# Gated MLP, two squared-ReLU MLPs and windowed attention with layer norms

A Trainium2 kernel in Tile, and a series of changes to it. Each change is traced through the code, then its result is given.

The kernel runs a gated block, an MLP, windowed attention with sinks and a second MLP over 256 tokens of width 2048. `Weights` streams 4 KiB-per-partition weight tiles by DMA into `w_raw`, and ScalarE and VectorE split each into `w_hi` and `w_lo`. `rows_product` and `cols_product` accumulate three products of high and low parts in PSUM tiles of tag "mm", while `gate`, `norm_transposed` and the steps of `attention` use tag "aux". Residuals, normalisation statistics and softmax run on VectorE and ScalarE, and GpSimd computes `rstd` and the masks. Tile orders readers and writers with semaphores, and `bufs` limits how many tiles of a tag are live.

## The inputs

The reference program's inputs, by name, type and shape:

~~~text
x: float32 [1, 256, 2048]
a_w_in: float32 [1, 2048, 4096]
a_b_in: float32 [1, 4096]
a_ln_v_g: float32 [1, 2048]
a_ln_v_b: float32 [1, 2048]
a_w_s: float32 [1, 8, 128, 128]
a_b_s: float32 [1, 8, 128]
a_w_out: float32 [1, 2048, 2048]
kv_w: float32 [2048, 512]
kv_b: float32 [512]
b_w_q: float32 [1, 2048, 2048]
b_b_q: float32 [1, 2048]
b_sinks: float32 [1, 32]
b_w_o: float32 [1, 2048, 2048]
mlp_w_up: float32 [2, 2048, 8192]
mlp_w_down: float32 [2, 8192, 2048]
ln_g: float32 [2, 2, 2048]
ln_b: float32 [2, 2, 2048]
~~~

## The kernel

This version passes the check below.

~~~python
from contextlib import ExitStack
import numpy as np
import concourse.bass as bass
import concourse.tile as tile
from concourse import mybir
from concourse._compat import with_exitstack
from concourse.masks import make_identity
F32 = mybir.dt.float32
F32R = mybir.dt.float32r
AF = mybir.ActivationFunctionType
ALU = mybir.AluOpType
AX = mybir.AxisListType
P = 128
S = 256
NT = S // P
D = 2048
NK = D // P
DFF = 4 * D
NFC = DFF // D
HD = 64
NQH = D // HD
NKV = 4
QPK = NQH // NKV
NG = 8
ALPHA = 4.0 ** 0.25
EPS = 1e-5
NEG = -3.0e38
TILE = 1024
RAW_AHEAD = 3
SPLIT_AHEAD = 3
class Weights:
    def __init__(self, nc, pool, tiles):
        self.nc, self.pool, self.tiles = nc, pool, tiles
        self.raw, self.parts = {}, {}
        self.n_raw = self.n_split = self.n_used = 0
    def ahead(self, n_raw, n_split):
        nc = self.nc
        while self.n_split < min(n_split, len(self.tiles)):
            self._load(self.n_split + 1)
            raw = self.raw.pop(self.n_split)
            hi = self.pool.tile([P, TILE], F32R, tag="w_hi", bufs=SPLIT_AHEAD + 1, name="w_hi")
            lo = self.pool.tile([P, TILE], F32R, tag="w_lo", bufs=SPLIT_AHEAD + 1, name="w_lo")
            nc.scalar.copy(out=hi, in_=raw)
            nc.vector.tensor_tensor(out=lo, in0=raw, in1=hi.bitcast(F32), op=ALU.subtract)
            self.parts[self.n_split] = (hi, lo)
            self.n_split += 1
        self._load(n_raw)
    def _load(self, n):
        while self.n_raw < min(n, len(self.tiles)):
            raw = self.pool.tile([P, TILE], F32, tag="w_raw", bufs=RAW_AHEAD + 1, name="w_raw")
            self.nc.sync.dma_start(out=raw, in_=self.tiles[self.n_raw])
            self.raw[self.n_raw] = raw
            self.n_raw += 1
    def get(self):
        n = self.n_used
        self.n_used += 1
        self.ahead(n + 1 + RAW_AHEAD, n + 1 + SPLIT_AHEAD)
        return self.parts.pop(n)
@with_exitstack
def trunk(ctx: ExitStack, tc: tile.TileContext, t, out):
    nc = tc.nc
    const = ctx.enter_context(tc.tile_pool(name="const", bufs=1))
    wpool = ctx.enter_context(tc.tile_pool(name="wpool", bufs=1))
    big = ctx.enter_context(tc.tile_pool(name="big", bufs=1))
    bc = ctx.enter_context(tc.tile_pool(name="bc", bufs=2))
    work = ctx.enter_context(tc.tile_pool(name="work", bufs=2))
    small = ctx.enter_context(tc.tile_pool(name="small", bufs=2))
    psum = ctx.enter_context(tc.tile_pool(name="psum", bufs=2, space=bass.MemoryType.PSUM))
    def tiles_of(name):
        w = t[name]
        return [w[i] for i in range(w.shape[0])]
    weights = Weights(nc, wpool, [
        x for name in ("win_v", "win_u", "wout", "up0", "down0", "kv", "wq", "wo", "up1", "down1")
        for x in ([] if name.startswith("down") else
                  mlp_order(tiles_of(name), tiles_of("down" + name[2:])) if name.startswith("up") else
                  tiles_of(name))
    ])
    ident = const.tile([P, P], F32, name="ident")
    make_identity(nc, ident)
    half = const.tile([P, 1], F32, name="half")
    nc.gpsimd.memset(half, -0.5)
    def load_const(name, shape, eng=None):
        c = const.tile(shape, F32, name=f"c_{name}")
        (eng or nc.gpsimd).dma_start(out=c, in_=t[name])
        return c
    def load_wide(name):
        c = bc.tile([P, D], F32, tag="wide", name=f"b_{name}")
        nc.gpsimd.dma_start(out=c, in_=t[name].partition_broadcast(P))
        return c
    def split(dst_hi, dst_lo, src):
        nc.scalar.copy(out=dst_hi, in_=src)
        nc.vector.tensor_tensor(out=dst_lo, in0=src, in1=dst_hi.bitcast(F32), op=ALU.subtract)
    def rows_product(stat, fillers=None):
        ps = psum.tile([P, NT, 512], F32, tag="mm", name="ps_r")
        for i in range(NK // 2):
            hi, lo = weights.get()
            for j in range(2):
                k = 2 * i + j
                wh, wl = hi[:, j * 512:(j + 1) * 512], lo[:, j * 512:(j + 1) * 512]
                for tok in range(NT):
                    xh = stat[:, k, tok * P:(tok + 1) * P]
                    xl = stat[:, k, S + tok * P:S + (tok + 1) * P]
                    first, last = k == 0, k == NK - 1
                    nc.tensor.matmul(out=ps[:, tok, :], lhsT=xh, rhs=wh, start=first, stop=False)
                    nc.tensor.matmul(out=ps[:, tok, :], lhsT=xh, rhs=wl, start=False, stop=False)
                    nc.tensor.matmul(out=ps[:, tok, :], lhsT=xl, rhs=wh, start=False, stop=last)
            if fillers is not None:
                fillers(i)
        return ps
    def cols_product(stat, fillers=None):
        ps = psum.tile([P, 2, 2 * S], F32, tag="mm", name="ps_c")
        for i in range(NK // 4):
            hi, lo = weights.get()
            for j in range(4):
                k = 4 * i + j
                for b in range(2):
                    w = slice(j * 256 + b * P, j * 256 + (b + 1) * P)
                    first, last = k == 0, k == NK - 1
                    def high():
                        nc.tensor.matmul(out=ps[:, b, :], lhsT=hi[:, w], rhs=stat[:, k, :],
                                         start=first, stop=last)
                    def low():
                        nc.tensor.matmul(out=ps[:, b, 0:S], lhsT=lo[:, w], rhs=stat[:, k, 0:S],
                                         start=False, stop=False)
                    if last:
                        low()
                        high()
                    else:
                        high()
                        low()
            if fillers is not None:
                fillers(i)
        return ps
    def gather_halves(ps, bias=None):
        part = work.tile([P, 2, S], F32, tag="part", name="part")
        if bias is None:
            nc.scalar.copy(out=part, in_=ps[:, :, S:])
        else:
            for b in range(2):
                nc.scalar.activation(out=part[:, b, :], in_=ps[:, b, S:], func=AF.Identity,
                                     bias=bias[:, b:b + 1])
        full = work.tile([P, 2, S], F32, tag="full", name="full")
        nc.vector.tensor_tensor(out=full, in0=ps[:, :, 0:S], in1=part, op=ALU.add)
        return full
    def stats_tile():
        return small.tile([P, NT, 4, 6], F32, tag="stats", name="stats")
    def moments(stats, tok):
        mv = small.tile([P, 2], F32, tag="mv", bufs=4, name="mv")
        nc.vector.bn_aggr(out=mv, in_=stats[:, tok])
        ve = small.tile([P, 1], F32, tag="ve", bufs=4, name="ve")
        nc.vector.tensor_scalar(out=ve, in0=mv[:, 1:2], scalar1=EPS, scalar2=None, op0=ALU.add)
        rstd = small.tile([P, 1], F32, tag="rstd", bufs=4, name="rstd")
        nc.gpsimd.tensor_tensor(out=rstd, in0=ve, in1=half, op=ALU.pow)
        return mv[:, 0:1], rstd
    def norm_transposed(acc, stats, g, b, xT):
        ms = [moments(stats, tok) for tok in range(NT)]
        for q in range(4):
            pt = psum.tile([P, 4, S], F32, tag="aux", name="pt")
            for tok in range(NT):
                mu, rstd = ms[tok]
                a = acc[:, tok, q * 512:(q + 1) * 512]
                nc.vector.tensor_scalar(out=a, in0=a, scalar1=mu, scalar2=rstd,
                                        op0=ALU.subtract, op1=ALU.mult)
                for k in range(4):
                    nc.tensor.transpose(out=pt[:, k, tok * P:(tok + 1) * P],
                                        in_=a[:, k * P:(k + 1) * P], identity=ident)
            for h in range(2):
                f = work.tile([P, 2, S], F32, tag="full", name="f")
                for k in range(2):
                    kk = 4 * q + 2 * h + k
                    nc.vector.tensor_scalar(out=f[:, k, :], in0=pt[:, 2 * h + k, :],
                                            scalar1=g[:, kk:kk + 1], scalar2=b[:, kk:kk + 1],
                                            op0=ALU.mult, op1=ALU.add)
                kk = slice(4 * q + 2 * h, 4 * q + 2 * h + 2)
                split(xT[:, kk, 0:S], xT[:, kk, S:], f)
    def norm_rows(x, g, b):
        for q in range(4):
            s = slice(q * 512, (q + 1) * 512)
            wide = [P, NT, 512]
            nc.vector.tensor_tensor(out=x[:, :, s], in0=x[:, :, s],
                                    in1=g[:, s].unsqueeze(1).to_broadcast(wide), op=ALU.mult)
            nc.vector.tensor_tensor(out=x[:, :, s], in0=x[:, :, s],
                                    in1=b[:, s].unsqueeze(1).to_broadcast(wide), op=ALU.add)
    def residual(acc, ps, n, stats, scale):
        s = slice(n * 512, (n + 1) * 512)
        for tok in range(NT):
            nc.vector.scalar_tensor_tensor(out=acc[:, tok, s], in0=acc[:, tok, s], scalar=scale,
                                           in1=ps[:, tok, :], op0=ALU.mult, op1=ALU.add)
            if stats is not None:
                nc.vector.bn_stats(out=stats[:, tok, n, :], in_=acc[:, tok, s])
    def mlp(x, xT, g0, b0):
        stats = stats_tile()
        for fc in range(NFC):
            hT = big.tile([P, NK, 2 * S], F32R, tag="hT", name="hT")
            for c in range(NK // 2):
                ps = cols_product(xT)
                full = gather_halves(ps)
                nc.vector.scalar_tensor_tensor(out=full, in0=full, scalar=0.0, in1=full,
                                               op0=ALU.max, op1=ALU.mult)
                split(hT[:, 2 * c:2 * c + 2, 0:S], hT[:, 2 * c:2 * c + 2, S:], full)
                if fc == 0 and c == 1:
                    norm_rows(x, g0, b0)
            for n in range(4):
                ps = rows_product(hT)
                residual(x, ps, n, stats if fc == NFC - 1 else None, ALPHA if fc == 0 else 1.0)
        return stats
    x = big.tile([P, NT, D], F32, tag="xa", name="x")
    xT = big.tile([P, NK, 2 * S], F32R, tag="xT", name="xT")
    ln_c = load_const("ln_c", [P, 6, NK])
    with tc.tile_pool(name="gating", bufs=1) as gp:
        raw = gp.tile([P, NK, S], F32, tag="uT", name="raw")
        for q in range(8):
            s = slice(2 * q, 2 * q + 2)
            (nc.scalar if q % 2 else nc.gpsimd).dma_start(out=raw[:, s, :], in_=t["xT"][:, s, :])
            if q == 0:
                weights.ahead(2, 1)
            split(xT[:, s, 0:S], xT[:, s, S:], raw[:, s, :])
        bv = []
        for n in range(4):
            bv.append(gp.tile([P, 512], F32, tag="bv", bufs=2, name="bv"))
            nc.gpsimd.dma_start(out=bv[n], in_=t["b_in_v"][:, n * 512:(n + 1) * 512].partition_broadcast(P))
        lnv_g = load_wide("lnv_g")
        lnv_b = load_wide("lnv_b")
        bu = gp.tile([P, NK], F32, name="bu")
        nc.gpsimd.dma_start(out=bu, in_=t["b_in_u"])
        bs = gp.tile([P, NG * P], F32, name="bs")
        nc.gpsimd.dma_start(out=bs, in_=t["b_s"].partition_broadcast(P))
        wsT = gp.tile([P, NG, P], F32, name="wsT")
        nc.gpsimd.dma_start(out=wsT, in_=t["w_sT"])
        nc.gpsimd.affine_select(out=wsT, in_=wsT, compare_op=ALU.is_ge, fill=0.0, base=0,
                                pattern=[[0, NG], [1, P]], channel_multiplier=-1)
        nc.gpsimd.dma_start(out=x, in_=t["x"].rearrange("(b p) d -> p b d", p=P))
        v = gp.tile([P, NT, D], F32, name="v")
        vstats = stats_tile()
        for n in range(4):
            ps = rows_product(xT)
            s = slice(n * 512, (n + 1) * 512)
            for tok in range(NT):
                tmp = work.tile([P, 512], F32, tag="part", name="tmp")
                nc.vector.tensor_tensor(out=tmp, in0=ps[:, tok, :], in1=bv[n], op=ALU.add)
                nc.scalar.activation(out=v[:, tok, s], in_=tmp, func=AF.Gelu)
                nc.vector.bn_stats(out=vstats[:, tok, n, :], in_=v[:, tok, s])
        def norm_v():
            for tok in range(NT):
                mu, rstd = moments(vstats, tok)
                for q in range(4):
                    s = slice(q * 512, (q + 1) * 512)
                    nc.vector.scalar_tensor_tensor(out=v[:, tok, s], in0=v[:, tok, s], scalar=mu,
                                                   in1=lnv_g[:, s], op0=ALU.subtract, op1=ALU.mult)
                    nc.vector.scalar_tensor_tensor(out=v[:, tok, s], in0=v[:, tok, s], scalar=rstd,
                                                   in1=lnv_b[:, s], op0=ALU.mult, op1=ALU.add)
        uT = gp.tile([P, NK, S], F32, tag="uT", name="uT")
        yT = big.tile([P, NK, 2 * S], F32R, tag="hT", name="yT")
        def gate(g):
            ps = psum.tile([P, 2, NT, P], F32, tag="aux", name="ps_g")
            for b in range(2):
                for c in range(NT):
                    d = (2 * g + b) * P
                    nc.tensor.matmul(out=ps[:, b, c, :], lhsT=v[:, c, d:d + P], rhs=wsT[:, g, :],
                                     start=True, stop=True)
            sg = work.tile([P, 2 * NT, P], F32, tag="part", name="sg")
            nc.vector.tensor_tensor(
                out=sg, in0=ps.rearrange("p b c i -> p (b c) i"),
                in1=bs[:, g * P:(g + 1) * P].unsqueeze(1).to_broadcast([P, 2 * NT, P]), op=ALU.add)
            y = work.tile([P, 2, S], F32, tag="full", name="y")
            nc.vector.tensor_tensor(out=y, in0=sg.rearrange("p (b c) i -> p b (c i)", b=2),
                                    in1=uT[:, 2 * g:2 * g + 2, :], op=ALU.mult)
            split(yT[:, 2 * g:2 * g + 2, 0:S], yT[:, 2 * g:2 * g + 2, S:], y)
        for c in range(NK // 2):
            ps = cols_product(xT)
            full = gather_halves(ps)
            for b in range(2):
                kk = 2 * c + b
                nc.scalar.activation(out=uT[:, kk, :], in_=full[:, b, :], func=AF.Gelu,
                                     bias=bu[:, kk:kk + 1])
            if c == 0:
                norm_v()
            if c >= 2:
                gate(c - 2)
        gate(6)
        gate(7)
    stats = stats_tile()
    g0, b0 = load_wide("ln_g00"), load_wide("ln_b00")
    for n in range(4):
        residual(x, rows_product(yT), n, stats, ALPHA)
    xT = big.tile([P, NK, 2 * S], F32R, tag="xT", name="xT1")
    norm_transposed(x, stats, ln_c[:, 0], ln_c[:, 1], xT)
    stats = mlp(x, xT, g0, b0)
    g0, b0 = load_wide("ln_g01"), load_wide("ln_b01")
    xT = big.tile([P, NK, 2 * S], F32R, tag="xT", name="xT2")
    norm_transposed(x, stats, ln_c[:, 2], ln_c[:, 3], xT)
    with tc.tile_pool(name="attn", bufs=2) as attn:
        cos = attn.tile([P, S], F32, bufs=1, name="cos")
        nc.gpsimd.dma_start(out=cos, in_=t["cos"])
        sin = attn.tile([P, S], F32, bufs=1, name="sin")
        nc.gpsimd.dma_start(out=sin, in_=t["sin"])
        bk = attn.tile([P, 2], F32, bufs=1, name="bk")
        nc.gpsimd.dma_start(out=bk, in_=t["b_k"])
        bq = attn.tile([P, NK], F32, bufs=1, name="bq")
        nc.gpsimd.dma_start(out=bq, in_=t["b_q"])
        bvv = attn.tile([P, NKV * HD], F32, bufs=1, name="bvv")
        nc.gpsimd.dma_start(out=bvv, in_=t["b_v"].partition_broadcast(P))
        sink = attn.tile([P, NQH], F32, bufs=1, name="sink")
        nc.gpsimd.dma_start(out=sink, in_=t["sinks"].partition_broadcast(P))
        mask = attn.tile([P, 2 * P], F32, bufs=1, name="mask")
        nc.gpsimd.memset(mask, 0.0)
        nc.gpsimd.affine_select(out=mask, in_=mask, compare_op=ALU.is_gt, fill=NEG, base=0,
                                pattern=[[1, 2 * P]], channel_multiplier=-1)
        nc.gpsimd.affine_select(out=mask, in_=mask, compare_op=ALU.is_ge, fill=NEG, base=P,
                                pattern=[[-1, 2 * P]], channel_multiplier=1)
        def rope(ps, bias, out_, scale):
            full = gather_halves(ps, bias)
            swap = attn.tile([P, 2, S], F32, tag="swap", name="swap")
            for q in range(4):
                src, dst = slice((q ^ 1) * 32, (q ^ 1) * 32 + 32), slice(q * 32, q * 32 + 32)
                if q % 2:
                    nc.scalar.copy(out=swap[dst], in_=full[src])
                else:
                    nc.vector.tensor_copy(out=swap[dst], in_=full[src])
            both = [P, 2, S]
            for a, table in ((full, cos), (swap, sin)):
                nc.vector.scalar_tensor_tensor(out=a, in0=a, scalar=scale,
                                               in1=table.unsqueeze(1).to_broadcast(both),
                                               op0=ALU.mult, op1=ALU.mult)
            nc.vector.tensor_tensor(out=out_, in0=full, in1=swap, op=ALU.add)
        kr = attn.tile([P, 2, S], F32, bufs=1, name="kr")
        rope(cols_product(xT), bk, kr, 1.0)
        kT = attn.tile([P, NKV, S], F32, bufs=1, name="kT")
        for g in range(NKV):
            src = kr[(g % 2) * HD:(g % 2 + 1) * HD, g // 2, :]
            nc.vector.tensor_copy(out=kT[0:HD, g, :], in_=src)
            nc.scalar.copy(out=kT[HD:P, g, :], in_=src)
        ps = psum.tile([P, NT, 512], F32, tag="mm", name="ps_v")
        for i in range(NK // 4):
            hi, lo = weights.get()
            for j in range(4):
                k = 4 * i + j
                wh, wl = hi[:, j * 256:(j + 1) * 256], lo[:, j * 256:(j + 1) * 256]
                for tok in range(NT):
                    o = ps[:, tok, 0:256]
                    xh = xT[:, k, tok * P:(tok + 1) * P]
                    xl = xT[:, k, S + tok * P:S + (tok + 1) * P]
                    first, last = k == 0, k == NK - 1
                    nc.tensor.matmul(out=o, lhsT=xh, rhs=wh, start=first, stop=False)
                    nc.tensor.matmul(out=o, lhsT=xh, rhs=wl, start=False, stop=False)
                    nc.tensor.matmul(out=o, lhsT=xl, rhs=wh, start=False, stop=last)
        vv = attn.tile([P, NT, NKV * HD], F32, bufs=1, name="vv")
        nc.vector.tensor_tensor(out=vv, in0=ps[:, :, 0:256],
                                in1=bvv.unsqueeze(1).to_broadcast([P, NT, NKV * HD]), op=ALU.add)
        oT = big.tile([P, NK, 2 * S], F32R, tag="hT", name="oT")
        def attention(g, qT):
            units = [(0, 0, 8, 1), (1, 0, 4, 2), (1, 4, 4, 2)]
            st = {}
            def scores(u):
                n, h0, nh, nb = units[u]
                sc = psum.tile([P, 1024], F32, tag="aux", name="sc")
                w = nb * P
                for h in range(h0, h0 + nh):
                    r = slice((h % 2) * HD, (h % 2 + 1) * HD)
                    i = (h % 2) * (nh // 2) + (h - h0) // 2
                    nc.tensor.matmul(out=sc[:, i * w:(i + 1) * w],
                                     lhsT=qT[r, h // 2, n * P:(n + 1) * P], rhs=kT[r, g, 0:w],
                                     start=True, stop=True)
                p = attn.tile([P, nh, w], F32, tag="p", name="p")
                m = mask[:, 2 * P - w:].unsqueeze(1).to_broadcast([P, nh, w])
                nc.vector.tensor_tensor(out=p, in0=sc.rearrange("p (h k) -> p h k", h=nh), in1=m,
                                        op=ALU.add)
                sk = sink[:, g * QPK + h0:g * QPK + h0 + nh].rearrange("p (j r) -> p r j", r=2)
                top = small.tile([P, nh], F32, tag="top", bufs=3, name="top")
                nc.vector.reduce_max(out=top, in_=p, axis=AX.X)
                top2 = top.rearrange("p (r j) -> p r j", r=2)
                nc.vector.tensor_tensor(out=top2, in0=top2, in1=sk, op=ALU.max)
                es = small.tile([P, nh], F32, tag="es", bufs=3, name="es")
                nc.vector.tensor_tensor(out=es.rearrange("p (r j) -> p r j", r=2), in0=sk, in1=top2,
                                        op=ALU.subtract)
                nc.vector.tensor_scalar(out=top, in0=top, scalar1=-1.0, scalar2=None, op0=ALU.mult)
                den = small.tile([P, nh], F32, tag="den", bufs=3, name="den")
                for i in range(nh):
                    nc.scalar.activation(out=p[:, i, :], in_=p[:, i, :], func=AF.Exp,
                                         bias=top[:, i:i + 1], accum_out=den[:, i:i + 1])
                nc.scalar.activation(out=es, in_=es, func=AF.Exp)
                rinv = small.tile([P, nh], F32, tag="rinv", bufs=3, name="rinv")
                nc.vector.tensor_tensor(out=rinv, in0=den, in1=es, op=ALU.add)
                nc.vector.reciprocal(out=rinv, in_=rinv)
                st["p", u], st["rinv", u] = p, rinv
            def flip(u):
                n, h0, nh, nb = units[u]
                p = st["p", u]
                ps = psum.tile([P, 8, P], F32, tag="aux", name="ps_p")
                for i in range(nh):
                    for b in range(nb):
                        nc.tensor.transpose(out=ps[:, i * nb + b, :], in_=p[:, i, b * P:(b + 1) * P],
                                            identity=ident)
                pT = attn.tile([P, 8, P], F32, tag="pT", name="pT")
                nc.scalar.copy(out=pT[:, 0:4, :], in_=ps[:, 0:4, :])
                nc.vector.tensor_copy(out=pT[:, 4:8, :], in_=ps[:, 4:8, :])
                st["pT", u] = pT
            def values(u):
                n, h0, nh, nb = units[u]
                pT = st["pT", u]
                if h0 == 0:
                    st["o", n] = attn.tile([P, QPK, HD], F32, tag="o", name="o")
                ps = psum.tile([P, nh, HD], F32, tag="aux", name="ps_o")
                for h in range(nh):
                    i = (h % 2) * (nh // 2) + h // 2
                    for b in range(nb):
                        nc.tensor.matmul(out=ps[:, h, :], lhsT=pT[:, i * nb + b, :],
                                         rhs=vv[:, b, g * HD:(g + 1) * HD],
                                         start=b == 0, stop=b == nb - 1)
                r = st["rinv", u].rearrange("p (r j) -> p j r", r=2)
                nc.vector.tensor_tensor(
                    out=st["o", n][:, h0:h0 + nh, :].rearrange("p (j r) d -> p j r d", r=2),
                    in0=ps.rearrange("p (j r) d -> p j r d", r=2),
                    in1=r.unsqueeze(3).to_broadcast([P, nh // 2, 2, HD]), op=ALU.mult)
            def turn(n):
                ps = psum.tile([P, 4, P], F32, tag="aux", name="ps_t")
                o = st["o", n].rearrange("p h d -> p (h d)")
                for b in range(4):
                    nc.tensor.transpose(out=ps[:, b, :], in_=o[:, b * P:(b + 1) * P], identity=ident)
                s = slice(n * P, (n + 1) * P)
                split(oT[:, 4 * g:4 * g + 4, s], oT[:, 4 * g:4 * g + 4, S + n * P:S + (n + 1) * P], ps)
            return [lambda: scores(0), lambda: scores(1), lambda: flip(0), lambda: scores(2),
                    lambda: values(0), lambda: flip(1), lambda: turn(0), lambda: values(1),
                    lambda: flip(2), lambda: values(2), lambda: turn(1)]
        steps = []
        def do_step(_):
            for _ in range(2):
                if steps:
                    steps.pop(0)()
        for g in range(NKV):
            qT = attn.tile([P, 4, S], F32, tag="qT", name="qT")
            for c in range(2):
                ps = cols_product(xT, do_step)
                rope(ps, bq[:, 4 * g + 2 * c:4 * g + 2 * c + 2], qT[:, 2 * c:2 * c + 2, :], HD ** -0.5)
            while steps:
                steps.pop(0)()
            if g == 0:
                norm_rows(x, g0, b0)
            steps = attention(g, qT)
        stats = stats_tile()
        g0, b0 = load_wide("ln_g10"), load_wide("ln_b10")
        for n in range(4):
            residual(x, rows_product(oT, do_step if n == 0 else None), n, stats, ALPHA)
    xT = big.tile([P, NK, 2 * S], F32R, tag="xT", name="xT3")
    norm_transposed(x, stats, ln_c[:, 4], ln_c[:, 5], xT)
    stats = mlp(x, xT, g0, b0)
    g0, b0 = load_wide("ln_g11"), load_wide("ln_b11")
    for tok in range(NT):
        mu, rstd = moments(stats, tok)
        for q in range(4):
            s = slice(q * 512, (q + 1) * 512)
            a = x[:, tok, s]
            nc.vector.scalar_tensor_tensor(out=a, in0=a, scalar=mu, in1=g0[:, s],
                                           op0=ALU.subtract, op1=ALU.mult)
            nc.vector.scalar_tensor_tensor(out=a, in0=a, scalar=rstd, in1=b0[:, s],
                                           op0=ALU.mult, op1=ALU.add)
            nc.sync.dma_start(out=out[tok * P:(tok + 1) * P, s], in_=a)
def mlp_order(up, down):
    n_up, n_down = len(up) // NFC, len(down) // NFC
    order = []
    for fc in range(NFC):
        order += up[fc * n_up:(fc + 1) * n_up] + down[fc * n_down:(fc + 1) * n_down]
    return order
def row_tiles(w):
    k, n = w.shape
    return w.reshape(k // 256, 2, P, n // 512, 512).transpose(3, 0, 2, 1, 4).reshape(-1, P, TILE)
def col_tiles(w):
    k, n = w.shape
    return w.reshape(k // 512, 4, P, n // 256, 256).transpose(3, 0, 2, 1, 4).reshape(-1, P, TILE)
def by_partition(v):
    return v.reshape(-1, P).T
def tables():
    f32 = np.float32
    freq = f32(10000.0) ** (-np.arange(0, HD, 2, dtype=f32) / f32(HD))
    ang = np.arange(S, dtype=f32)[:, None] * freq[None, :]
    cos, sin = np.cos(ang).T, np.sin(ang).T
    return np.concatenate([cos] * 4).astype(f32), np.concatenate([-sin, sin] * 2).astype(f32)
def layout(i):
    a = {k: np.asarray(v) for k, v in i.items()}
    x = a["x"][0]
    d = {"x": x, "xT": x.reshape(S, NK, P).transpose(2, 1, 0)}
    d["win_v"], d["win_u"] = row_tiles(a["a_w_in"][0][:, D:]), col_tiles(a["a_w_in"][0][:, :D])
    d["wout"] = row_tiles(a["a_w_out"][0])
    kv, kb = a["kv_w"], NKV * HD
    d["kv"] = np.concatenate([col_tiles(kv[:, :kb]), col_tiles(kv[:, kb:])])
    d["wq"], d["wo"] = col_tiles(a["b_w_q"][0]), row_tiles(a["b_w_o"][0])
    for l in range(2):
        d[f"up{l}"] = col_tiles(a["mlp_w_up"][l])
        d[f"down{l}"] = np.concatenate(
            [row_tiles(a["mlp_w_down"][l][fc * D:(fc + 1) * D]) for fc in range(NFC)])
    d["b_in_v"], d["b_in_u"] = a["a_b_in"][:, D:], by_partition(a["a_b_in"][0, :D])
    d["lnv_g"], d["lnv_b"] = a["a_ln_v_g"], a["a_ln_v_b"]
    d["b_s"] = a["a_b_s"].reshape(1, NG * P)
    d["w_sT"] = a["a_w_s"][0].transpose(2, 0, 1)
    g, b = a["ln_g"], a["ln_b"]
    d["ln_c"] = np.stack([by_partition(v) for v in (g[0, 0], b[0, 0], g[0, 1], b[0, 1], g[1, 0], b[1, 0])], 1)
    for l in range(2):
        for s in range(2):
            d[f"ln_g{l}{s}"], d[f"ln_b{l}{s}"] = g[l, s][None], b[l, s][None]
    d["cos"], d["sin"] = tables()
    d["b_k"], d["b_v"] = by_partition(a["kv_b"][:kb]), a["kv_b"][None, kb:]
    d["b_q"] = by_partition(a["b_b_q"][0])
    d["sinks"] = a["b_sinks"]
    return {k: np.ascontiguousarray(v) for k, v in d.items()}
def kernel(**inputs):
    import concourse.bacc as bacc
    from concourse.bass_utils import run_bass_kernel_spmd
    arrays = layout(inputs)
    nc = bacc.Bacc("TRN2", target_bir_lowering=False, num_devices=1)
    t = {k: nc.dram_tensor(f"in_{k}", v.shape, mybir.dt.from_np(v.dtype), kind="ExternalInput").ap()
         for k, v in arrays.items()}
    out = nc.dram_tensor("out", (S, D), F32, kind="ExternalOutput").ap()
    with tile.TileContext(nc) as tc:
        trunk(tc, t, out)
    r = run_bass_kernel_spmd(nc, [{f"in_{k}": v for k, v in arrays.items()}], core_ids=[0])
    return r.results[0]["out"].reshape(1, S, D)
~~~

## The check

Each version is built for the chip and then run in the instruction-level simulator with its race detector on. The run must end, and the outputs must be finite and agree with the reference within bounds. A version can fail by a data race (a PSUM bank conflict among them), a semaphore race, a deadlock, NaN or inf, wrong values, a read of memory that it has not written, or a refusal by the build. The simulator fills memory that was never written with NaN and refuses most reads of bytes that still belong to an earlier tile. Tile gives a tile its slot at its first write; tiles of one tag take their slots in the order in which the code first writes them, while other ready work may be reordered; a deadlock over slots is found when the kernel is built.

## Change 1, to the kernel above

~~~diff
--- before.py
+++ after.py
@@ -355,9 +355,9 @@
                 n, h0, nh, nb = units[u]
                 sc = psum.tile([P, 1024], F32, tag="aux", name="sc")
                 w = nb * P
-                for h in range(h0, h0 + nh):
+                for i in range(nh):
+                    h = h0 + i
                     r = slice((h % 2) * HD, (h % 2 + 1) * HD)
-                    i = (h % 2) * (nh // 2) + (h - h0) // 2
                     nc.tensor.matmul(out=sc[:, i * w:(i + 1) * w],
                                      lhsT=qT[r, h // 2, n * P:(n + 1) * P], rhs=kT[r, g, 0:w],
                                      start=True, stop=True)
~~~

The change makes `scores` place each head's score block in `sc` in plain head order instead of even heads first and odd heads second. Two things are to be checked: whether matmuls reading partitions 0-63 and those reading 64-127 of `qT` write different PSUM banks of `sc`, and whether block `i` of `p` holds the head that `sk`, `rinv` and `values` assign to it.

`sc` is `[P, 1024]` in F32, 4096 bytes a partition, so it spans two PSUM banks of 512 columns. In unit `(0, 0, 8, 1)` `w` is 128, and blocks 0 to 3 lie in the first bank. With `h = h0 + i`, head 0 has `r` at 0:64 and writes columns 0-127, while head 1 has `r` at 64:128 and writes columns 128-255. Both outputs cover 128 partitions of one bank. The two matmuls follow each other on TensorE with no wait between them. The Trainium skill, page "PSUM — Partial Sum Buffer", states that matmul writes from different row tiles into one bank and quadrant collide unless software orders them. The second score matmul races the first, on a chip as well.

`sk` is rearranged `"p (j r) -> p r j"`, and `values` reads block `(h % 2) * (nh // 2) + h // 2`, so both take block 1 for head 2, while it now holds head 1. This second fault would show only in values compared after the run; the race comes while scores are written.

Verdict: it fails with a data race.

Result: the version failed with a data race.

~~~text
PsumBankConflict: PSUM bank conflict (core 0): PE WRITE(sc_8386) and the earlier PE WRITE(sc_8386) both use PSUM bank 4, partitions 0-31, and nothing orders them: the earlier instruction is PE instruction #5265 and engine PE is only synchronized with PE instructions through #5200. PSUM collision: two Tensor Engine matmuls from different row tiles (stationary operands at SBUF partitions 0 and 64, tiling mode 64x128) write the same PSUM bank quadrant (partitions 0-127 and 0-127) without ordering. The PE array runs different row tiles of one tiling mode concurrently; on trn2 this is NRT error 1004 (PSUM_COLLISION) at 4 or more fp32 columns per matmul and silently wrong sums at 1-2 columns. Order the two with a semaphore wait, or put them on different banks. (neuron-cc's scheduler fences such pairs, in a pass concourse does not run; Tile serializes the accesses to each PSUM bank.)
[cut]
~~~

## Change 2, to the kernel above

~~~diff
--- before.py
+++ after.py
@@ -29,28 +29,38 @@
 RAW_AHEAD = 3
 SPLIT_AHEAD = 3
 class Weights:
-    def __init__(self, nc, pool, tiles):
-        self.nc, self.pool, self.tiles = nc, pool, tiles
+    def __init__(self, tc, pool, tiles):
+        self.tc, self.nc, self.pool, self.tiles = tc, tc.nc, pool, tiles
+        self.others = []
         self.raw, self.parts = {}, {}
         self.n_raw = self.n_split = self.n_used = 0
     def ahead(self, n_raw, n_split):
         nc = self.nc
         while self.n_split < min(n_split, len(self.tiles)):
-            self._load(self.n_split + 1)
+            self.load(self.n_split + 1)
             raw = self.raw.pop(self.n_split)
             hi = self.pool.tile([P, TILE], F32R, tag="w_hi", bufs=SPLIT_AHEAD + 1, name="w_hi")
             lo = self.pool.tile([P, TILE], F32R, tag="w_lo", bufs=SPLIT_AHEAD + 1, name="w_lo")
-            nc.scalar.copy(out=hi, in_=raw)
-            nc.vector.tensor_tensor(out=lo, in0=raw, in1=hi.bitcast(F32), op=ALU.subtract)
+            for s in self.pieces(self.n_split):
+                nc.scalar.copy(out=hi[:, s], in_=raw[:, s])
+                nc.vector.tensor_tensor(out=lo[:, s], in0=raw[:, s], in1=hi[:, s].bitcast(F32),
+                                        op=ALU.subtract)
             self.parts[self.n_split] = (hi, lo)
             self.n_split += 1
-        self._load(n_raw)
-    def _load(self, n):
+        self.load(n_raw)
+    def pieces(self, n):
+        return [slice(0, TILE // 2), slice(TILE // 2, TILE)] if n == 0 else [slice(0, TILE)]
+    def load(self, n):
         while self.n_raw < min(n, len(self.tiles)):
             raw = self.pool.tile([P, TILE], F32, tag="w_raw", bufs=RAW_AHEAD + 1, name="w_raw")
-            self.nc.sync.dma_start(out=raw, in_=self.tiles[self.n_raw])
+            for s in self.pieces(self.n_raw):
+                self.dma(raw[:, s], self.tiles[self.n_raw][:, s])
             self.raw[self.n_raw] = raw
             self.n_raw += 1
+            if self.others:
+                self.dma(*self.others.pop(0))
+    def dma(self, out, in_):
+        self.tc.keep_in_program_order(self.nc.sync.dma_start(out=out, in_=in_))
     def get(self):
         n = self.n_used
         self.n_used += 1
@@ -69,7 +79,7 @@
     def tiles_of(name):
         w = t[name]
         return [w[i] for i in range(w.shape[0])]
-    weights = Weights(nc, wpool, [
+    weights = Weights(tc, wpool, [
         x for name in ("win_v", "win_u", "wout", "up0", "down0", "kv", "wq", "wo", "up1", "down1")
         for x in ([] if name.startswith("down") else
                   mlp_order(tiles_of(name), tiles_of("down" + name[2:])) if name.startswith("up") else
@@ -79,6 +89,8 @@
     make_identity(nc, ident)
     half = const.tile([P, 1], F32, name="half")
     nc.gpsimd.memset(half, -0.5)
+    warm = const.tile([P, 1], F32, name="warm")
+    nc.scalar.activation(out=warm, in_=half, func=AF.Gelu)
     def load_const(name, shape, eng=None):
         c = const.tile(shape, F32, name=f"c_{name}")
         (eng or nc.gpsimd).dma_start(out=c, in_=t[name])
@@ -206,38 +218,46 @@
         return stats
     x = big.tile([P, NT, D], F32, tag="xa", name="x")
     xT = big.tile([P, NK, 2 * S], F32R, tag="xT", name="xT")
-    ln_c = load_const("ln_c", [P, 6, NK])
     with tc.tile_pool(name="gating", bufs=1) as gp:
         raw = gp.tile([P, NK, S], F32, tag="uT", name="raw")
         for q in range(8):
-            s = slice(2 * q, 2 * q + 2)
-            (nc.scalar if q % 2 else nc.gpsimd).dma_start(out=raw[:, s, :], in_=t["xT"][:, s, :])
-            if q == 0:
-                weights.ahead(2, 1)
-            split(xT[:, s, 0:S], xT[:, s, S:], raw[:, s, :])
-        bv = []
+            for k in ([slice(0, 1), slice(1, 2)] if q == 0 else [slice(2 * q, 2 * q + 2)]):
+                weights.dma(raw[:, k, :], t["xT"][:, k, :])
+                if k.start == 0:
+                    weights.load(1)
+                split(xT[:, k, 0:S], xT[:, k, S:], raw[:, k, :])
+            weights.ahead(q + 2, q + 1 if q < SPLIT_AHEAD else 0)
+        bv = gp.tile([P, D], F32, tag="v", name="bv")
         for n in range(4):
-            bv.append(gp.tile([P, 512], F32, tag="bv", bufs=2, name="bv"))
-            nc.gpsimd.dma_start(out=bv[n], in_=t["b_in_v"][:, n * 512:(n + 1) * 512].partition_broadcast(P))
-        lnv_g = load_wide("lnv_g")
-        lnv_b = load_wide("lnv_b")
+            s = slice(n * 512, (n + 1) * 512)
+            weights.others.append((bv[:, s], t["b_in_v"][:, s].partition_broadcast(P)))
+        bs = gp.tile([P, NG * P], F32, name="bs")
+        wsT = gp.tile([P, NG, P], F32, name="wsT")
+        lnv_g = bc.tile([P, D], F32, tag="wide", name="lnv_g")
+        lnv_b = bc.tile([P, D], F32, tag="wide", name="lnv_b")
         bu = gp.tile([P, NK], F32, name="bu")
-        nc.gpsimd.dma_start(out=bu, in_=t["b_in_u"])
-        bs = gp.tile([P, NG * P], F32, name="bs")
-        nc.gpsimd.dma_start(out=bs, in_=t["b_s"].partition_broadcast(P))
-        wsT = gp.tile([P, NG, P], F32, name="wsT")
-        nc.gpsimd.dma_start(out=wsT, in_=t["w_sT"])
-        nc.gpsimd.affine_select(out=wsT, in_=wsT, compare_op=ALU.is_ge, fill=0.0, base=0,
-                                pattern=[[0, NG], [1, P]], channel_multiplier=-1)
-        nc.gpsimd.dma_start(out=x, in_=t["x"].rearrange("(b p) d -> p b d", p=P))
+        ln_c = const.tile([P, 6, NK], F32, name="ln_c")
+        weights.others.append((wsT, t["w_sT"]))
+        for w, name in ((lnv_g, "lnv_g"), (lnv_b, "lnv_b")):
+            for s in (slice(0, D // 2), slice(D // 2, D)):
+                weights.others.append((w[:, s], t[name][:, s].partition_broadcast(P)))
+        weights.others.append((bu, t["b_in_u"]))
+        weights.others.append((bs, t["b_s"].partition_broadcast(P)))
+        for b in range(NT):
+            for s in (slice(0, D // 2), slice(D // 2, D)):
+                weights.others.append((x[:, b, s], t["x"][b * P:(b + 1) * P, s]))
+        weights.others.append((ln_c, t["ln_c"]))
         v = gp.tile([P, NT, D], F32, name="v")
         vstats = stats_tile()
         for n in range(4):
             ps = rows_product(xT)
+            if n == 0:
+                nc.gpsimd.affine_select(out=wsT, in_=wsT, compare_op=ALU.is_ge, fill=0.0, base=0,
+                                        pattern=[[0, NG], [1, P]], channel_multiplier=-1)
             s = slice(n * 512, (n + 1) * 512)
             for tok in range(NT):
                 tmp = work.tile([P, 512], F32, tag="part", name="tmp")
-                nc.vector.tensor_tensor(out=tmp, in0=ps[:, tok, :], in1=bv[n], op=ALU.add)
+                nc.vector.tensor_tensor(out=tmp, in0=ps[:, tok, :], in1=bv[:, s], op=ALU.add)
                 nc.scalar.activation(out=v[:, tok, s], in_=tmp, func=AF.Gelu)
                 nc.vector.bn_stats(out=vstats[:, tok, n, :], in_=v[:, tok, s])
         def norm_v():
~~~

The change moves the opening loads onto one program-ordered sync queue fed by `weights.others`, adds a `warm` activation, gives `bv` the tag "v" and moves the `wsT` mask after the first `rows_product`. Two things are to be checked: whether the DMA into `wsT` is issued ahead of the `affine_select` on it, and whether `v` can take its slot while `bv` still has readers.

The `q` loop loads weight tiles 0 to 8 with `weights.others` empty. Each later raw tile pops one transfer, the first at get 6, counting from 0. The product for `n == 0` uses gets 0 to 7 and so issues only two `bv` pieces. `wsT` is fifth in the list and goes out at get 10, in the next product. The `affine_select` under `if n == 0:` therefore reads an unwritten `wsT`. That fault needs a run to show, and the build meets the next one first.

`bv` and `v` share tag "v" in `gp`, whose `bufs=1` gives one slot. `bv` takes it by its DMA and keeps it until eight adds, two for each `n`, have read it. The two adds of `n == 0` fill both "part" slots of `work` with `tmp`. Each `tmp` is freed by the Gelu that writes `v`, and that Gelu waits for the slot of `bv`. The third add waits for a "part" slot, so six reads of `bv` never happen. The circle is closed: a deadlock at build.

Verdict: it deadlocks.

Result: the version deadlocked.

~~~text
DeadlockException: Deadlock detected!
Tile v_158 (needed by I-298, InstActivation from kernel.py::261) is waiting for a slot of tag 'v' (without tag= or offset=, a tile's tag is its name) of pool 'gating' (bufs=1); all of that tag's slots are held by bv_151.
Tile b_ln_g00_1657 (needed by I-1658, InstDMACopy from kernel.py::100) is waiting for a slot of tag 'wide' of pool 'bc' (bufs=2); all of that tag's slots are held by lnv_b_155, lnv_g_154.
Tile tmp_457 (needed by I-458, InstTensorTensor from kernel.py::260) is waiting for a slot of tag 'part' of pool 'work' (bufs=2); all of that tag's slots are held by tmp_296, tmp_300.
Tile ps_r_624 (needed by I-631, InstMatmult from kernel.py::116) is waiting for a slot of tag 'mm' of pool 'psum' (bufs=2); all of that tag's slots are held by ps_r_304, ps_r_465.
[cut]
~~~

## Change 3, to the kernel above

~~~diff
--- before.py
+++ after.py
@@ -26,7 +26,7 @@
 EPS = 1e-5
 NEG = -3.0e38
 TILE = 1024
-RAW_AHEAD = 3
+RAW_AHEAD = 4
 SPLIT_AHEAD = 3
 class Weights:
     def __init__(self, nc, pool, tiles):
@@ -44,6 +44,7 @@
             nc.vector.tensor_tensor(out=lo, in0=raw, in1=hi.bitcast(F32), op=ALU.subtract)
             self.parts[self.n_split] = (hi, lo)
             self.n_split += 1
+            self._load(min(n_raw, self.n_split + RAW_AHEAD - SPLIT_AHEAD))
         self._load(n_raw)
     def _load(self, n):
         while self.n_raw < min(n, len(self.tiles)):
@@ -83,8 +84,8 @@
         c = const.tile(shape, F32, name=f"c_{name}")
         (eng or nc.gpsimd).dma_start(out=c, in_=t[name])
         return c
-    def load_wide(name):
-        c = bc.tile([P, D], F32, tag="wide", name=f"b_{name}")
+    def load_wide(name, n=D):
+        c = bc.tile([P, n], F32, tag=f"wide{n}", name=f"b_{name}", bufs=3 if n == D else 1)
         nc.gpsimd.dma_start(out=c, in_=t[name].partition_broadcast(P))
         return c
     def split(dst_hi, dst_lo, src):
~~~

The change raises `RAW_AHEAD` to 4, interleaves raw loads with splits in `ahead`, and gives the wide tiles a size-based tag with three buffers. Two things are to be checked: whether `ahead` still loads and splits each weight tile once, in list order, with a `w_raw` slot available, and whether all pools open together fit in SBUF with the added `w_raw` and wide slots.

`_load` takes index `self.n_raw` and raises it by one, so each tile is loaded once and in list order; `n_split` does the same for splits. `RAW_AHEAD - SPLIT_AHEAD` is 1, so the added call loads only the tile after those already split. A load therefore finds the two readers of the tile five loads back already in the code before it, and the five `w_raw` slots recycle. This place holds.

The pools opened before `gating` are now, per partition: `wpool` 5 + 4 + 4 slots of 4 KiB, 52 KiB; `big` 16 + 32 + 32, 80 KiB; `bc` three slots of 8 KiB, 24 KiB; `work` 8 KiB. That is 164 KiB, with `const` and `small` still to add. The Trainium skill, page "SBUF — State Buffer", gives about 208 KiB usable, so under 44 KiB remains. `gating` needs "uT" 16, `v` 16, "bv" 4, `bs` 4, `wsT` 4 and `bu` 64 bytes, which is 44.0625 KiB. The pool does not fit, and the build refuses it.

Verdict: the build refuses it.

Result: the version was refused by the build.

~~~text
ValueError: Not enough space for pool "gating" with 44.0625 kb per partition, max_allocated=0 in MemoryType.SB. There was 41.8125 kb per partition left
  Pool allocated at kernel.py:211
  line 515, in kernel: trunk(tc, t, out)
~~~

## Change 4, to the kernel above

~~~diff
--- before.py
+++ after.py
@@ -29,28 +29,38 @@
 RAW_AHEAD = 3
 SPLIT_AHEAD = 3
 class Weights:
-    def __init__(self, nc, pool, tiles):
-        self.nc, self.pool, self.tiles = nc, pool, tiles
+    def __init__(self, tc, pool, tiles):
+        self.tc, self.nc, self.pool, self.tiles = tc, tc.nc, pool, tiles
+        self.others = []
         self.raw, self.parts = {}, {}
         self.n_raw = self.n_split = self.n_used = 0
     def ahead(self, n_raw, n_split):
         nc = self.nc
         while self.n_split < min(n_split, len(self.tiles)):
-            self._load(self.n_split + 1)
+            self.load(self.n_split + 1)
             raw = self.raw.pop(self.n_split)
             hi = self.pool.tile([P, TILE], F32R, tag="w_hi", bufs=SPLIT_AHEAD + 1, name="w_hi")
             lo = self.pool.tile([P, TILE], F32R, tag="w_lo", bufs=SPLIT_AHEAD + 1, name="w_lo")
-            nc.scalar.copy(out=hi, in_=raw)
-            nc.vector.tensor_tensor(out=lo, in0=raw, in1=hi.bitcast(F32), op=ALU.subtract)
+            for s in self.pieces(self.n_split):
+                nc.scalar.copy(out=hi[:, s], in_=raw[:, s])
+                nc.vector.tensor_tensor(out=lo[:, s], in0=raw[:, s], in1=hi[:, s].bitcast(F32),
+                                        op=ALU.subtract)
             self.parts[self.n_split] = (hi, lo)
             self.n_split += 1
-        self._load(n_raw)
-    def _load(self, n):
+        self.load(n_raw)
+    def pieces(self, n):
+        return [slice(0, TILE // 2), slice(TILE // 2, TILE)] if n == 0 else [slice(0, TILE)]
+    def load(self, n):
         while self.n_raw < min(n, len(self.tiles)):
             raw = self.pool.tile([P, TILE], F32, tag="w_raw", bufs=RAW_AHEAD + 1, name="w_raw")
-            self.nc.sync.dma_start(out=raw, in_=self.tiles[self.n_raw])
+            for s in self.pieces(self.n_raw):
+                self.dma(raw[:, s], self.tiles[self.n_raw][:, s])
             self.raw[self.n_raw] = raw
             self.n_raw += 1
+            if self.others:
+                self.dma(*self.others.pop(0))
+    def dma(self, out, in_):
+        self.tc.keep_in_program_order(self.nc.sync.dma_start(out=out, in_=in_))
     def get(self):
         n = self.n_used
         self.n_used += 1
@@ -69,7 +79,7 @@
     def tiles_of(name):
         w = t[name]
         return [w[i] for i in range(w.shape[0])]
-    weights = Weights(nc, wpool, [
+    weights = Weights(tc, wpool, [
         x for name in ("win_v", "win_u", "wout", "up0", "down0", "kv", "wq", "wo", "up1", "down1")
         for x in ([] if name.startswith("down") else
                   mlp_order(tiles_of(name), tiles_of("down" + name[2:])) if name.startswith("up") else
@@ -79,6 +89,8 @@
     make_identity(nc, ident)
     half = const.tile([P, 1], F32, name="half")
     nc.gpsimd.memset(half, -0.5)
+    warm = const.tile([P, 1], F32, name="warm")
+    nc.scalar.activation(out=warm, in_=half, func=AF.Gelu)
     def load_const(name, shape, eng=None):
         c = const.tile(shape, F32, name=f"c_{name}")
         (eng or nc.gpsimd).dma_start(out=c, in_=t[name])
@@ -210,34 +222,43 @@
     with tc.tile_pool(name="gating", bufs=1) as gp:
         raw = gp.tile([P, NK, S], F32, tag="uT", name="raw")
         for q in range(8):
-            s = slice(2 * q, 2 * q + 2)
-            (nc.scalar if q % 2 else nc.gpsimd).dma_start(out=raw[:, s, :], in_=t["xT"][:, s, :])
-            if q == 0:
-                weights.ahead(2, 1)
-            split(xT[:, s, 0:S], xT[:, s, S:], raw[:, s, :])
-        bv = []
+            for k in ([slice(0, 1), slice(1, 2)] if q == 0 else [slice(2 * q, 2 * q + 2)]):
+                weights.dma(raw[:, k, :], t["xT"][:, k, :])
+                if k.start == 0:
+                    weights.load(1)
+                split(xT[:, k, 0:S], xT[:, k, S:], raw[:, k, :])
+            weights.ahead(q + 2, q + 1 if q < SPLIT_AHEAD else 0)
+        bv = gp.tile([P, D], F32, name="bv")
         for n in range(4):
-            bv.append(gp.tile([P, 512], F32, tag="bv", bufs=2, name="bv"))
-            nc.gpsimd.dma_start(out=bv[n], in_=t["b_in_v"][:, n * 512:(n + 1) * 512].partition_broadcast(P))
-        lnv_g = load_wide("lnv_g")
-        lnv_b = load_wide("lnv_b")
+            s = slice(n * 512, (n + 1) * 512)
+            weights.others.append((bv[:, s], t["b_in_v"][:, s].partition_broadcast(P)))
+        bs = gp.tile([P, NG * P], F32, name="bs")
+        wsT = gp.tile([P, NG, P], F32, name="wsT")
+        lnv_g = bc.tile([P, D], F32, tag="wide", name="lnv_g")
+        lnv_b = bc.tile([P, D], F32, tag="wide", name="lnv_b")
         bu = gp.tile([P, NK], F32, name="bu")
-        nc.gpsimd.dma_start(out=bu, in_=t["b_in_u"])
-        bs = gp.tile([P, NG * P], F32, name="bs")
-        nc.gpsimd.dma_start(out=bs, in_=t["b_s"].partition_broadcast(P))
-        wsT = gp.tile([P, NG, P], F32, name="wsT")
-        nc.gpsimd.dma_start(out=wsT, in_=t["w_sT"])
-        nc.gpsimd.affine_select(out=wsT, in_=wsT, compare_op=ALU.is_ge, fill=0.0, base=0,
-                                pattern=[[0, NG], [1, P]], channel_multiplier=-1)
-        nc.gpsimd.dma_start(out=x, in_=t["x"].rearrange("(b p) d -> p b d", p=P))
+        ln_c = const.tile([P, 6, NK], F32, name="ln_c")
+        weights.others.append((wsT, t["w_sT"]))
+        for w, name in ((lnv_g, "lnv_g"), (lnv_b, "lnv_b")):
+            for s in (slice(0, D // 2), slice(D // 2, D)):
+                weights.others.append((w[:, s], t[name][:, s].partition_broadcast(P)))
+        weights.others.append((bu, t["b_in_u"]))
+        weights.others.append((bs, t["b_s"].partition_broadcast(P)))
+        for b in range(NT):
+            for s in (slice(0, D // 2), slice(D // 2, D)):
+                weights.others.append((x[:, b, s], t["x"][b * P:(b + 1) * P, s]))
+        weights.others.append((ln_c, t["ln_c"]))
         v = gp.tile([P, NT, D], F32, name="v")
         vstats = stats_tile()
         for n in range(4):
             ps = rows_product(xT)
+            if n == 1:
+                nc.gpsimd.affine_select(out=wsT, in_=wsT, compare_op=ALU.is_ge, fill=0.0, base=0,
+                                        pattern=[[0, NG], [1, P]], channel_multiplier=-1)
             s = slice(n * 512, (n + 1) * 512)
             for tok in range(NT):
                 tmp = work.tile([P, 512], F32, tag="part", name="tmp")
-                nc.vector.tensor_tensor(out=tmp, in0=ps[:, tok, :], in1=bv[n], op=ALU.add)
+                nc.vector.tensor_tensor(out=tmp, in0=ps[:, tok, :], in1=bv[:, s], op=ALU.add)
                 nc.scalar.activation(out=v[:, tok, s], in_=tmp, func=AF.Gelu)
                 nc.vector.bn_stats(out=vstats[:, tok, n, :], in_=v[:, tok, s])
         def norm_v():
~~~

The change puts the opening loads on a program-ordered sync queue, feeds side loads through `weights.others`, adds `warm`, and masks `wsT` after the second `rows_product`. Two things are to be checked: whether every transfer in `weights.others`, that of `wsT` included, is issued ahead of the code that uses its tile, and whether the ordered queue always advances when a `w_raw` load waits for a slot.

The `q` loop loads weight tiles 0 to 8 with `weights.others` empty. Get n, counted from 0, loads up to tile n+3, so get 6 pops the first transfer. The product for `n == 0` (gets 0 to 7) issues two `bv` pieces. That for `n == 1` issues the other two, `wsT` at get 10, the `lnv_g` and `lnv_b` halves and `bu`. Gets 16 to 21 issue `bs`, `x` and `ln_c`. Each add has its `bv` piece, the `affine_select` stands after get 15, and the rest are read after all four products.

With four `w_raw` slots, tile m waits for the split of tile m-4. From tile 9 on, that split and the matmuls freeing its `w_hi` slot stand earlier in the code. Tiles 7 and 8 wait for splits in gets 0 and 1. Tile 3 takes the fourth `w_hi` slot; tile 4 needs the matmuls of get 0, which read `xT` slices 0 and 1, loaded ahead in the queue. Those splits are ready work that may pass the last `xT` splits, so the queue advances.

Verdict: it passes the check.

Result: the version passed the check.

## Change 5, on top of change 4

~~~diff
--- before.py
+++ after.py
@@ -218,7 +218,6 @@
         return stats
     x = big.tile([P, NT, D], F32, tag="xa", name="x")
     xT = big.tile([P, NK, 2 * S], F32R, tag="xT", name="xT")
-    ln_c = load_const("ln_c", [P, 6, NK])
     with tc.tile_pool(name="gating", bufs=1) as gp:
         raw = gp.tile([P, NK, S], F32, tag="uT", name="raw")
         for q in range(8):
~~~

The change removes the early `load_const` of `ln_c`, leaving the later `ln_c` tile that is filled through `weights.others`. Two things are to be checked: whether no instruction uses the removed tile before `ln_c` is assigned again, and whether the queued DMA into the remaining `ln_c` is issued before the first `norm_transposed` reads it.

After the removed line, the next statement naming `ln_c` is `ln_c = const.tile([P, 6, NK], F32, name="ln_c")` inside the `gating` block. The rows loop, `norm_v` and `gate` do not name it. The removed tile was a separate one, named `c_ln_c` by `load_const`, and the version it starts from rebinds the Python name before any read. Its DMA on the GpSimd queue fed no instruction, so nothing loses an operand or a wait.

`weights.others` holds sixteen transfers: four `bv`, one `wsT`, four `lnv`, `bu`, `bs`, four `x`, and `ln_c` last. The `q` loop loads tiles 0 to 8 while the list is empty, and each raw tile from get 6 on pops one. The sixteenth goes out at get 21, inside the `rows_product` of `n == 2`, which covers gets 16 to 23. It writes the whole `[P, 6, NK]` tile. `norm_transposed(x, stats, ln_c[:, 0], ln_c[:, 1], xT)` comes after that product and all of `wout`, so Tile makes its reads wait for that DMA.

Verdict: it passes the check.

Result: the version passed the check.

## Change 6, on top of change 5

~~~diff
--- before.py
+++ after.py
@@ -89,8 +89,6 @@
     make_identity(nc, ident)
     half = const.tile([P, 1], F32, name="half")
     nc.gpsimd.memset(half, -0.5)
-    warm = const.tile([P, 1], F32, name="warm")
-    nc.scalar.activation(out=warm, in_=half, func=AF.Gelu)
     def load_const(name, shape, eng=None):
         c = const.tile(shape, F32, name=f"c_{name}")
         (eng or nc.gpsimd).dma_start(out=c, in_=t[name])
~~~

The change removes the `warm` tile and the Gelu activation that wrote it from `half` at the start of the kernel. Two things are to be checked: whether no later instruction depends on `warm` or on that activation having run, and whether the first Gelu that writes `v` still runs with its activation table loaded.

`warm` is a `[P, 1]` tile in `const`, written by one activation from `half`, and no other printed line names it. `half` is still written by `nc.gpsimd.memset(half, -0.5)`. Its remaining reader is the `ALU.pow` in `moments`, which takes it as `in1` on GpSimd and is ordered after the memset by Tile. Removing the activation takes away one reader of `half` and one `const` slot; no instruction loses an input or a semaphore.

The first Gelu is now `nc.scalar.activation(out=v[:, tok, s], in_=tmp, func=AF.Gelu)` at `n` 0 and `tok` 0. Before it the printed code gives ScalarE only `nc.scalar.copy`. The Trainium skill, page "ScalarE: Activation LUTs", states that copy appears in every table set and that a compiler pass puts a table load before every activation that needs one. The load thus stands before whichever Gelu comes first and does not depend on `warm`. What can move is its time, about 2.7 microseconds, from the start of the kernel towards that Gelu; the values of `v` are unaffected.

Verdict: it passes the check.

Result: the version passed the check.

## Change 7, on top of change 5

~~~diff
--- before.py
+++ after.py
@@ -227,7 +227,7 @@
                     weights.load(1)
                 split(xT[:, k, 0:S], xT[:, k, S:], raw[:, k, :])
             weights.ahead(q + 2, q + 1 if q < SPLIT_AHEAD else 0)
-        bv = gp.tile([P, D], F32, name="bv")
+        bv = gp.tile([P, D], F32, tag="v", name="bv")
         for n in range(4):
             s = slice(n * 512, (n + 1) * 512)
             weights.others.append((bv[:, s], t["b_in_v"][:, s].partition_broadcast(P)))
~~~

The change gives the bias tile `bv` the tag "v", the tag that the tile `v` has by default in the pool `gp`. Two things are to be checked: whether all reads of `bv` can finish before the first write to `v` needs the tag's slot, and whether the slot's size and lifetime cover both the `[P, D]` and the `[P, NT, D]` tile.

`gp` is opened with `bufs=1`, and `v` has no `tag=`, so its tag is "v", which `bv` now carries too: two tiles, one slot. `bv` takes it with its first DMA, at get 6. Its readers are eight adds, two for each of `n` 0 to 3, and the slot is free only after the last. The first write to `v` is the Gelu of `n` 0 and `tok` 0, which follows the first add. That add and the one of `tok` 1 can run, and their `tmp` tiles take both slots of "part" in `work`. Each `tmp` is released by its Gelu, and the Gelu waits for the slot of `v`. The add of `n` 1 and `tok` 0 waits for a "part" slot, so six reads of `bv` stay undone and `bv` keeps the slot. The circle closes.

For size, the shared slot takes the larger tile: `v` needs 16 KiB a partition and `bv` 8 KiB, so both would fit. The lifetimes overlap over all four rounds, and the build finds the deadlock.

Verdict: it deadlocks.

Result: the version deadlocked.

~~~text
DeadlockException: Deadlock detected!
Tile v_158 (needed by I-297, InstActivation from kernel.py::261) is waiting for a slot of tag 'v' (without tag= or offset=, a tile's tag is its name) of pool 'gating' (bufs=1); all of that tag's slots are held by bv_151.
Tile b_ln_g00_1657 (needed by I-1658, InstDMACopy from kernel.py::100) is waiting for a slot of tag 'wide' of pool 'bc' (bufs=2); all of that tag's slots are held by lnv_b_155, lnv_g_154.
Tile tmp_457 (needed by I-458, InstTensorTensor from kernel.py::260) is waiting for a slot of tag 'part' of pool 'work' (bufs=2); all of that tag's slots are held by tmp_295, tmp_299.
Tile ps_r_624 (needed by I-631, InstMatmult from kernel.py::116) is waiting for a slot of tag 'mm' of pool 'psum' (bufs=2); all of that tag's slots are held by ps_r_303, ps_r_465.
[cut]
~~~
